# A change to a kernel

A Trainium2 kernel in raw Bass. Each change is traced through the code before it is run; then its result is given, and at the end why.

## The inputs

From the reference program:

~~~python
D_MODEL = 1024
BATCH = 1
SEQ = 1024
DEPTH = 1
GRID_W = 64
CTX_LEN = 256
D_MIX = D_MODEL
F_WIDTH = D_MIX // 4
N_FGROUPS = 4
FGROUP_DIM = F_WIDTH // N_FGROUPS
SSD_WIDTH = D_MIX - F_WIDTH
SSD_HEAD_DIM = 64
SSD_HEADS = SSD_WIDTH // SSD_HEAD_DIM
SSD_GROUPS = 4
HEADS_PER_GROUP = SSD_HEADS // SSD_GROUPS
D_STATE = 128
BC_WIDTH = SSD_GROUPS * D_STATE
CONV_DIM = SSD_WIDTH + 2 * BC_WIDTH
D_CONV = 7
CHUNK = 128
XBC_OFF = F_WIDTH + SSD_WIDTH
IN_WIDTH = XBC_OFF + CONV_DIM + 2 * SSD_HEADS
D_FF = -(-8 * D_MODEL // (3 * 256)) * 256
N_MOD = 6
EPS = 1e-6
DEPTH_2 = 2
N_MIXERS = 2
N_ATTN_LAYERS = (DEPTH_2 + 1) // 2
N_POOL_LAYERS = DEPTH_2 // 2
N_HEADS = 16
QK_NOPE_DIM = 64
QK_ROPE_DIM = 32
V_HEAD_DIM = 64
Q_LORA_RANK = 256
KV_LORA_RANK = 128
ROPE_THETA = 10000.0
Q_BLOCK = 128
POOL_WINDOWS = (2, 4, 8, 16)
N_POOL_GROUPS = 4
POOL_GROUP_DIM = D_MODEL // N_POOL_GROUPS
N_EXPERT_GROUPS = 8
EXPERTS_PER_GROUP = 8
TOP_K_IN_GROUP = 2
D_EXPERT = 256
LN_EPS = 1e-5
def setup_inputs(seed=0):
    out = dict(first_inputs(seed))
    for name, value in second_inputs(seed + 1).items():
        if name != "x":
            out[name + "_2"] = value
    return out
def setup_inputs(seed=0):
    import zlib
    import numpy as np
    out = dict(_drawn_inputs(seed))
    spreads = {}
    factors = {'ctx': 3.363,
     'b_ada': 2.746,
     'conv_b': 6.462,
     'd_skip': 7.714,
     'mla_q_norm_2': 8.0,
     'mla_kv_norm_2': 8.0,
     'pool_b_2': 3.255,
     'moe_b_grp_2': 21.82,
     'moe_b_exp_2': 24.087}
    for name, (base, spread) in spreads.items():
        noise = np.random.default_rng([zlib.crc32(name.encode()), seed]).standard_normal(out[name].shape)
        drawn = base * np.exp(spread * noise) if base else spread * noise
        out[name] = __import__('jax').numpy.asarray(drawn.astype(out[name].dtype))
    for name, factor in factors.items():
        out[name] = (out[name] * factor).astype(out[name].dtype)
    return out
~~~

## The kernel

This version passes the check below. Parts that the changes do not touch are left out, as marked.

~~~python
from contextlib import ExitStack
import numpy as np
import concourse.bass as bass
from concourse import mybir
F32 = mybir.dt.float32
F32R = mybir.dt.float32r
I32 = mybir.dt.int32
U32 = mybir.dt.uint32
BF16 = mybir.dt.bfloat16
ALU = mybir.AluOpType
ACT = mybir.ActivationFunctionType
AX = mybir.AxisListType
ds = bass.ds
P = 128
L = 1024
D = 1024
LC = 256
NT = L // P
# ... lines 19 to 51 left out
MAIN = sum(WINDOW_PASSES)
# ... lines 53 to 59 left out
C_ID, C_UP, C_LO, C_SUP, C_NEG, C_IOTA, C_TOK, C_CB, C_SB, C_FREQ = 0, 128, 256, 384, 512, 640, 768, 784, 912, 1040
# ... lines 61 to 120 left out
def keep_busy(pe, K, bank, count):
    for _ in range(count):
        pe.matmul(K.ps[bank][:, :], K.cst[:, C_ID:C_ID + P], K.cst[:, 0:512], start=True, stop=True)
# ... lines 124 to 126 left out
        def sb(n, s, d=F32):
            return ctx.enter_context(nc.sbuf_tensor("ada_" + n, s, d))
# ... lines 129 to 131 left out
        rows = sb("rows", [NCOL, P])
        mod = sb("mod", [P, 512])
        bada, both = K.XFc[:, :, :].rearrange("p a b -> p (a b)")[0:1, 0:2048], sb("both", [1, 2])
# ... lines 135 to 138 left out
        ss, rs, junk = sb("ss", [P, NTT]), sb("rs", [P, NTT]), sb("junk", [P, D])
        x_in = [K.sem(f"ada_x{t}") for t in range(NTT)]
        sq, var, root, inv, scaled_a, scaled_v, turned, out_a, out_v, ab = (
            K.sem("ada_" + n) for n in ("sq", "var", "root", "inv", "scaleda", "scaledv", "turned", "outa", "outv", "ab"))
        ones_ok, copied = K.sem("ada_ones"), K.sem("ada_copied")
# ... lines 144 to 152 left out
        ident = K.cst[:, C_ID:C_ID + P]
# ... lines 154 to 289 left out
    K.wz = flat[:, 0:6 * L].rearrange("p (k n) -> p k n", k=KD)
    K.wu = flat[:, 6 * L:8 * L].rearrange("p (k n) -> p k n", k=KD)
    K.late = [flat[:, 10 * L:12 * L], flat[:, 12 * L:14 * L]]
    K.z_in, K.u_in, K.dt_in, K.g_in = (K.sem("pj_" + n) for n in ("z_in", "u_in", "dt_in", "g_in"))
# ... lines 294 to 305 left out
    ps = K.ps
# ... lines 307 to 310 left out
        def sb(n, s, d=F32):
            return ctx.enter_context(nc.sbuf_tensor("pj_" + n, s, d))
# ... lines 313 to 348 left out
        modT, l_ok, one = sb("modT", [P, 16]), K.sem("pj_lok"), sb("one", [P, P])
# ... lines 350 to 354 left out
        ident = K.cst[:, C_ID:C_ID + P]
# ... lines 356 to 490 left out
                def pair(i, base, with_ctx):
                    for s in range(2):
                        if s == 1 and base == 0:
                            pe.wait_ge(v_join, len(V_JOINED))
                        pe.wait_ge(c_lo, i * 2 + (2 * base + s + 1))
                        pe.wait_ge(padded[s], i + base + 1)
                        for k in range(KD):
                            for w, high, n in ((w_hi, True, 0), (w_hi, False, 1), (w_lo, True, 2)):
                                for h in range(2):
                                    x = HH[h][:, k, :] if high else HL[:, k, h * 512:(h + 1) * 512]
                                    last = pe.matmul(ps[3 * s + h][:, :], w[s][:, k, :], x, start=k == 0 and n == 0, stop=k == KD - 1 and n == 2)
                                if with_ctx:
                                    x = HHc[:, k, :] if high else HLc[:, k, :]
                                    last = pe.matmul(ps[3 * s + 2][:, 0:LC], w[s][:, k, :], x, start=k == 0 and n == 0, stop=k == KD - 1 and n == 2)
                        last.then_inc(mm[s], 1)
# ... lines 506 to 726 left out
                def pair(i, base, with_ctx, more=True):
                    for s in range(2):
                        m = (i + base) * 2 + s
                        dve.wait_ge(padded[s], i + base + 2)
                        dve.wait_ge(silud[s], i + base + 1)
                        for tap in range(TAPS):
                            w = cw[:, ds(m, 1), tap]
                            if tap == 0:
                                last = dve.tensor_scalar(acc[s][:, :, :], pad[s][:, :, 0:ROW], w, cb[:, ds(m, 1)], ALU.mult, ALU.add)
                                if with_ctx:
                                    last = dve.tensor_scalar(accc[s][:, :], padc[s][:, 0:LC], w, cb[:, ds(m, 1)], ALU.mult, ALU.add)
                            else:
                                last = dve.scalar_tensor_tensor(out=acc[s][:, :, :], in0=pad[s][:, :, tap:tap + ROW], scalar=w,
                                                         in1=acc[s][:, :, :], op0=ALU.mult, op1=ALU.add)
                                if with_ctx:
                                    last = dve.scalar_tensor_tensor(out=accc[s][:, :], in0=padc[s][:, tap:tap + LC], scalar=w,
                                                             in1=accc[s][:, :], op0=ALU.mult, op1=ALU.add)
                            if tap == 2 and more:
                                dve.wait_ge(c_hi, i * 2 + (2 * base + s + 3))
                                dve.tensor_tensor(w_lo[s][:, :, :], wbuf[:, s, :, :], w_hi[s][:, :, :].bitcast(F32), ALU.subtract).then_inc(c_lo, 1)
                            if tap < TAPS - 1:
                                dve.drain()
                        last.then_inc(convd[s], 1)
# ... lines 750 to 755 left out
    XF, XFc, TOK, ps, cst = K.XF, K.XFc, K.TOK, K.ps, K.cst
    Y = XF[:, 0:6, :].rearrange("p a b -> p (a b)").rearrange("p (t n) -> p t n", n=SW)
    K.Y = Y
    ident = cst[:, C_ID:C_ID + P]
# ... lines 760 to 768 left out
        def sb(n, s, d=F32):
            return ctx.enter_context(nc.sbuf_tensor("sd_" + n, s, d))
        dt, cs, ecs, W, Eend = K.dt, K.cs, K.ecs, K.W, K.Eend
        E = [sb("E0", [P, NH, P])[:, :, :], xfc[:, 0:NH * P].rearrange("p (h q) -> p h q", q=P), sb("E2", [P, NH, P])[:, :, :]]
# ... lines 773 to 802 left out
        K.v_back, K.z_back = K.sem("sd_vback"), K.sem("sd_zback")
# ... lines 804 to 1006 left out
    Y, ZT, V, HT, X, ps = K.Y, K.ZT, K.V, K.HT, K.X, K.ps
    ident = K.cst[:, C_ID:C_ID + P]
# ... lines 1009 to 1011 left out
        def sb(n, s, d=F32):
            return ctx.enter_context(nc.sbuf_tensor("mo_" + n, s, d))
# ... lines 1014 to 1022 left out
        junk = sb("junk", [P, D])
# ... lines 1024 to 1029 left out
        K.x_out = [K.sem(f"mo_xout{t}") for t in range(NT)]
# ... lines 1031 to 1183 left out
                def norm(t):
                    dve.wait_ge(sq2, t + 1)
                    dve.tensor_scalar(st[:, 0, t:t + 1], st[:, 2, t:t + 1], 1.0 / D, EPS, ALU.mult, ALU.add).then_inc(var2, 1)
                    dve.wait_ge(rt2, t + 1)
                    dve.reciprocal(st[:, 1, t:t + 1], st[:, 1, t:t + 1]).then_inc(inv, 1)
                    dve.wait_ge(inv, t + 2)
                    dve.scalar_tensor_tensor(out=X[:, t, :], in0=X[:, t, :], scalar=st[:, 1, t:t + 1], in1=K.G1[:, :],
                                             op0=ALU.mult, op1=ALU.mult)
                    dve.drain()
                    dve.wait_ge(x_in[t % 2], 16 * (t // 2 + 1))
                    dve.tensor_tensor(X[:, t, :], X[:, t, :], xin[:, t % 2, :], ALU.add).then_inc(addd, 1)
# ... lines 1195 to 1221 left out
    ps, X = K.ps, K.X
    ident = K.cst[:, C_ID:C_ID + P]
# ... lines 1224 to 1226 left out
        def sb(n, s, d=F32):
            return ctx.enter_context(nc.sbuf_tensor("gu_" + n, s, d))
        with nc.sbuf_tensor("gu_er", [P, 8, 512], F32R, align_bytes=LINE) as under:
            er = under
        early = ctx.enter_context(nc.sbuf_tensor("gu_e", [P, 8, 512], F32, align_bytes=LINE))
# ... lines 1232 to 1239 left out
        sums, ms = sb("s", [P, 4, 4, P]), sb("ms", [P, 4, 512])
# ... lines 1241 to 1245 left out
        rows = [xreg_r[:, 4 * D + i * D:4 * D + (i + 1) * D] for i in range(4)]
# ... lines 1247 to 1257 left out
        K.gu_silud = silud
# ... lines 1259 to 1548 left out
    K.dn_raw = [xreg[:, 6 * D + s * D:6 * D + (s + 1) * D].rearrange("p (a n) -> p a n", n=512) for s in (2, 3, 0, 1)]
    K.dn_in = [K.sem(f"dn_r{s}") for s in range(NRAW)]
# ... lines 1551 to 1561 left out
def down(nc, K, A, xreg):
    ps, X = K.ps, K.X
# ... lines 1564 to 1566 left out
    with ExitStack() as ctx:
        def sb(n, s, d=F32):
            return ctx.enter_context(nc.sbuf_tensor("dn_" + n, s, d))
        ops = [sb(f"op{s}", [P, 4, 512], F32R) for s in range(NSLOT)]
        raw = K.dn_raw
        K.dn_extra = extra = sb("extra", [P, NRAW, 512])
        t1, t2 = sb("t1", [P, NPAIR, 512]), sb("t2", [P, NPAIR, 512])
        xin = sb("xin", [P, NX, D])
        sq, root, eps = sb("sq", [P, 2, NT]), sb("root", [P, NT]), sb("eps", [P, 1])
        junk = K.G1
# ... lines 1577 to 1581 left out
        formed, d_hi, d_lo, done, copied, post, ones, squared, total, rooted, gained, fin, mulled, mid_ok, mid_out = (
# ... lines 1583 to 1593 left out
        with nc.Block() as block:
# ... lines 1595 to 1632 left out
            def _(act):
# ... lines 1634 to 1651 left out
                def square(t, h, counted):
                    act.wait_ge(post, counted)
                    cols = slice(0, D) if h is None else slice(512 * h, 512 * (h + 1))
                    act.activation(junk[:, cols], X[:, t, cols], ACT.Square, accum_out=sq[:, h or 0, t:t + 1]).then_inc(squared, 1)
                    act.drain()
                def square_root(t):
                    if t >= 4:
                        act.wait_ge(total, t - 3)
                    act.activation(root[:, t:t + 1], sq[:, 0, t:t + 1], ACT.Sqrt, scale=1.0 / D, bias=eps[:, 0:1]).then_inc(rooted, 1)
# ... lines 1661 to 1678 left out
            def _(pool):
                pool.memset(eps[:, :], EPS).then_inc(ones, 1)
                def gain(t, h, counted):
                    pool.wait_ge(squared, counted)
                    cols = slice(0, D) if h is None else slice(512 * h, 512 * (h + 1))
                    pool.tensor_tensor(X[:, t, cols], X[:, t, cols], K.G2[:, cols], ALU.mult).then_inc(gained, 1)
# ... lines 1685 to 1691 left out
            def _(dve):
# ... lines 1693 to 1721 left out
                def finish(t):
                    dve.wait_ge(rooted, t + 1)
                    dve.reciprocal(root[:, t:t + 1], root[:, t:t + 1])
                    dve.drain()
                    dve.wait_ge(gained, t + 1 if t < 4 else t + 5)
                    dve.wait_ge(x_in[t % NX], 16 * (t // NX + 1))
                    dve.scalar_tensor_tensor(out=X[:, t, :], in0=X[:, t, :], scalar=root[:, t:t + 1], in1=xin[:, t % NX, :],
                                             op0=ALU.mult, op1=ALU.add).then_inc(fin, 1)
# ... lines 1730 to 1751 left out
def first_block(nc, K, A, lasting):
    K.midrow = nc.dram_tensor("midrow", [P, 7, NPAIR, 512], F32).ap()
    with ExitStack() as ctx, ExitStack() as x_ctx, ExitStack() as h_ctx:
        def right(stack, n, s, d=F32, line=32):
            return stack.enter_context(nc.sbuf_tensor(n, s, d, side="right", align_bytes=line))
        K.x_ss = right(ctx, "x_ss", [P, NT])
        K.G1, K.G2 = right(ctx, "G1", [P, D], line=LINE), right(ctx, "G2", [P, D])
        with ExitStack() as under:
            high = right(under, "x1r", [P, 10 * D], F32R)
        half = high[:, 0:KD * 512], high[:, NT * SW:NT * SW + KD * 512]
        K.HH = [h.rearrange("p (k n) -> p k n", k=KD) for h in half]
        K.HHc = high[:, KD * 512:KD * 512 + KD * LC].rearrange("p (k n) -> p k n", k=KD)
        xreg = right(x_ctx, "x1", [P, 10 * D])
        K.XC = xreg[:, :].rearrange("p (t n) -> p t n", n=D)
        K.X = K.XC[:, 0:NT, :]
        K.ZT = xreg[:, 0:NT * SW].rearrange("p (t n) -> p t n", n=SW)
        K.V = xreg[:, NT * SW:NT * SW + NT * 512].rearrange("p (t n) -> p t n", n=512)
        with ExitStack() as under:
            low = right(under, "h1r", [P, 10 * D], F32R)
        K.HL = low[:, 0:KD * L].rearrange("p (k t) -> p k t", t=L)
        K.HLc = low[:, KD * L:KD * L + KD * LC].rearrange("p (k t) -> p k t", t=LC)
        hreg = right(h_ctx, "h1", [P, 10 * D])
        K.HT = hreg[:, 0:KD * L].rearrange("p (k t) -> p k t", t=L)
        K.HTc = hreg[:, KD * L:KD * L + KD * LC].rearrange("p (k t) -> p k t", t=LC)
        K.TOK = hreg[:, :].rearrange("p (t n) -> p t n", n=SW + 512)
        K.hraw = hreg[:, :]
# ... lines 1778 to 1799 left out
        K.X = lasting.enter_context(nc.sbuf_tensor("x2", [P, NT, D], F32, align_bytes=LINE))[:, :, :]
# ... lines 1801 to 1807 left out
    K.wq_hi, K.wq_lo = ([[None, None] for s in range(2)] for n in range(2))
    K.wk_hi, K.wk_lo = [None, None], [None, None]
# ... lines 1810 to 1814 left out
        K.wk_hi[s], K.wk_lo[s] = place(2, 64), place(2, 64)
    K.CKV_hi, K.CKV_lo = place(1, L)[:, 0, :], place(1, L)[:, 0, :]
    K.CQ_hi = place(2, L)
# ... lines 1818 to 1840 left out
        last = pool.tensor_tensor(lo, x[:, :, :], hi.bitcast(F32), ALU.subtract)
    return last
def latents(nc, K, A):
    X, HT, ps, cst = K.X, K.HT, K.ps, K.cst
    ident = cst[:, C_ID:C_ID + P]
# ... lines 1846 to 1848 left out
    with ExitStack() as ctx:
        def sb(n, s, d=F32):
            return ctx.enter_context(nc.sbuf_tensor("la_" + n, s, d))
# ... lines 1852 to 1854 left out
        junk = sb("junk", [P, QL])
# ... lines 1856 to 1860 left out
        (w_in, p_in, pr, tr0, ev0, mm, ev, sq, var, rt, rc, nm, rope, sins, tr, eva, evv, vmm, ve, one) = (K.sem("la_" + n) for n in (
            "w_in", "p_in", "pr", "tr0", "ev0", "mm", "ev", "sq", "var", "rt", "rc", "nm", "rope", "sins", "tr", "eva", "evv", "vmm", "ve", "one"))
        src = [(T3, 0), (T3, 64), (KR, 0), (KR, 64), (lat, QL), (lat, 0), (lat, P)]
# ... lines 1864 to 1868 left out
        stored = K.sem("la_stored")
        with nc.Block() as block:
# ... lines 1871 to 1916 left out
            def _(act):
# ... lines 1918 to 1934 left out
                for n in range(0, NS, 2):
                    act.wait_ge(tr, n + 1)
                    to, rows, col = goes[n // 2]
# ... lines 1938 to 1957 left out
            def _(dve):
# ... lines 1959 to 2002 left out
                def evict(f):
                    n = 2 * f + 1
                    dve.wait_ge(tr, n + 1)
                    to, rows, col = goes[f]
# ... lines 2007 to 2039 left out
def attention(nc, K, A):
    ps, cst = K.ps, K.cst
    ident = cst[:, C_ID:C_ID + P]
# ... lines 2043 to 2045 left out
    with ExitStack() as ctx:
        def sb(n, s, d=F32):
            return ctx.enter_context(nc.sbuf_tensor("at_" + n, s, d))
# ... lines 2049 to 2056 left out
        sums, rs = sb("sums", [P, 2, NT, 2]), sb("rs", [P, 2, NT, 2])
# ... lines 2058 to 2061 left out
        def bank(n):
            return K.psum[:, 2 * (n % 2):2 * (n % 2) + 2, :].rearrange("p b n -> p (b n)")
# ... lines 2064 to 2068 left out
        with nc.Block() as block:
# ... lines 2070 to 2098 left out
            def _(pe):
# ... lines 2100 to 2109 left out
                def keys(n, p):
# ... lines 2111 to 2113 left out
                    for c in range(2):
                        cols = slice(c * 512, (c + 1) * 512)
# ... lines 2116 to 2118 left out
                def queries(n, p, w):
                    bank_free(n)
                    for c in range(2):
                        cols = slice(c * 512, (c + 1) * 512)
# ... lines 2123 to 2276 left out
def attention_output(nc, K, A, R):
    OF, X, ps, HT = K.HT, K.X, K.ps, K.VV
    ident = K.cst[:, C_ID:C_ID + P]
    NR = 8 + NE
    with ExitStack() as ctx:
        def sb(n, s, d=F32):
            return ctx.enter_context(nc.sbuf_tensor("ao_" + n, s, d))
# ... lines 2284 to 2292 left out
        (mm, done, gb_in, wr_in, var, root, rstd, normed, bd, turned, copied, lg, stored) = (K.sem("ao_" + n) for n in (
            "mm", "done", "gb_in", "wr_in", "var", "root", "rstd", "normed", "bd", "turned", "copied", "lg", "stored"))
        with nc.Block() as block:
# ... lines 2296 to 2314 left out
            def _(pe):
# ... lines 2316 to 2323 left out
                def logits(t):
# ... lines 2325 to 2327 left out
                    bank, at = R.place[t]
# ... lines 2329 to 2332 left out
                def products(t, h, k):
                    cols = slice(h * 512, (h + 1) * 512)
# ... lines 2335 to 2429 left out
        def sb(n, s, d=F32):
            return ctx.enter_context(nc.sbuf_tensor("mla_" + n, s, d))
# ... lines 2432 to 2435 left out
        K.CQ = ctx.enter_context(nc.sbuf_tensor("mla_CQ", [P, 2, L], F32, align_bytes=LINE))
        K.CKV = sb("CKV", [P, L])
        K.KT = [[sb(f"KT{s}{w}", [P, L]) for w in range(2)] for s in range(2)]
        K.CS = [sb(f"CS{w}", [P, L]) for w in range(2)]
        K.VV = sb("VV", [P, NT, D])
        K.wo_in = K.sem("mla_wo_in", lasting=True)
        pairs = ExitStack()
        K.wq = [[pairs.enter_context(nc.sbuf_tensor(f"mla_wq{s}{w}", [P, 2, P], F32, side="right")) for w in range(2)] for s in range(2)]
        K.wk = [pairs.enter_context(nc.sbuf_tensor(f"mla_wk{s}", [P, 2, 64], F32, side="right")) for s in range(2)]
# ... lines 2445 to 2450 left out
        K.WO = sb("WO", [P, KD, D])
# ... lines 2452 to 2454 left out
        K.routing = R = routing_buffers(nc, K, "ro0_", (6, 7, 0), ((0, 4), (4, NT - 1), (NT - 1, NT)))
        attention_output(nc, K, A, R)
def expert_weights(sp, K, A, layer, e, slot, sem):
    src = A["moe_w"][layer][ds(e, 1)].rearrange("e g p n -> p (e g) n")
# ... lines 2459 to 2479 left out
def load_piece(sp, K, A, layer, n, j, e, sem):
    src = A["moe_w"][layer][ds(e, 1)][:, n % GRANULES].rearrange("e p n -> p (e n)")
# ... lines 2482 to 2485 left out
def load_last_pieces(sp, K, A, layer, experts_of):
    for k in range(2):
        for j, e in enumerate(experts_of):
            src = A["moe_w"][layer][ds(e, 1)][:, LAST % GRANULES, :, k * D:(k + 1) * D].rearrange("e p n -> p (e n)")
# ... lines 2490 to 2494 left out
def routing_buffers(nc, K, tag, banks, calls):
# ... lines 2496 to 2499 left out
    def sb(n, s, d=F32):
        return R.ctx.enter_context(nc.sbuf_tensor(tag + n, s, d, side="right"))
# ... lines 2502 to 2515 left out
def choose_experts(dve, K, R, a, b):
# ... lines 2517 to 2519 left out
    bank, at = R.place[a]
# ... lines 2521 to 2558 left out
def routing(nc, K, A, layer, tag, R):
# ... lines 2560 to 2562 left out
    with ExitStack() as ctx:
        def sb(n, s, d=F32):
            return ctx.enter_context(nc.sbuf_tensor(tag + n, s, d))
# ... lines 2566 to 2571 left out
        one, before, code, numbers = (sb(n, [P, P], BF16) for n in ("one", "before", "code", "numbers"))
# ... lines 2573 to 2710 left out
def overflow_routing(nc, K, tag, R):
    ps, cst, F = K.ps, K.cst, K.F
    with ExitStack() as ctx:
        def sb(n, s, d=F32):
            return ctx.enter_context(nc.sbuf_tensor(tag + n, s, d))
# ... lines 2716 to 2796 left out
def ranked_experts(nc, K, A, layer, tag, ctx, E):
    ps, cst = K.ps, K.cst
    ident = cst[:, C_ID:C_ID + P]
# ... lines 2800 to 2814 left out
    def sb(n, s, d=F32):
        return ctx.enter_context(nc.sbuf_tensor(tag + n, s, d))
# ... lines 2817 to 2845 left out
    def gpsimd(pool):
        def rows(q):
# ... lines 2848 to 3014 left out
def experts(nc, K, A, layer, tag, first, count, w_in, w_base):
    ps, cst = K.ps, K.cst
    ident = cst[:, C_ID:C_ID + P]
# ... lines 3018 to 3199 left out
def moe(nc, K, A, layer, R, after):
    with ExitStack() as ctx:
        def sb(n, s, d=F32):
            return ctx.enter_context(nc.sbuf_tensor(f"moe{layer}_" + n, s, d, align_bytes=LINE))
# ... lines 3204 to 3222 left out
        with ExitStack() as under:
            for i in range(AT_TOP):
                K.place.append(under.enter_context(nc.sbuf_tensor(f"moe{layer}_top{i}", [P, PIECE], F32, side="right"))[:, :])
        E = Memory()
# ... lines 3227 to 3251 left out
def between_experts(nc, K, A, R, ctx, E):
    ps = K.ps
    ident = K.cst[:, C_ID:C_ID + P]
    NR = 8 + NE
    X, hr, NX, NN = K.X, K.hreg, 7, 3
    early, late = E.early, E.late
    def sb(n, s, d=F32):
        return ctx.enter_context(nc.sbuf_tensor("be_" + n, s, d))
# ... lines 3260 to 3264 left out
    junk = hr[:, 7 * D:8 * D]
# ... lines 3266 to 3270 left out
    eps = sb("eps", [P, 1])
    s1, m1, q1, d1, o1 = (sb(n, [P, NT]) for n in ("s1", "m1", "q1", "d1", "o1"))
    s2, t2, m2, q2, d2, o2 = (sb(n, [P, NT, k]) for n, k in (("s2", 2), ("t2", 1), ("m2", 1), ("q2", 1), ("d2", 1), ("o2", 1)))
    x_in = [K.sem(f"be_x{t}") for t in range(NT)]
    y_in = [K.sem(f"be_y{i}") for i in range(NX)]
# ... lines 3276 to 3279 left out
    def sync(sp):
        src = K.yrow.rearrange("(t p c) n -> t p c n", p=P, c=2)
        def load_x(t):
            sp.dma_start(X[:, t, :], K.xrow[t * P:(t + 1) * P, :]).then_inc(x_in[t], 16)
        def load_y(t):
            sp.dma_start(y[t % NX], src[t]).then_inc(y_in[t % NX], 16)
# ... lines 3286 to 3292 left out
        sp.wait_ge(E.multiplied, MAIN)
        for scattered, count in E.scattered:
            sp.wait_ge(scattered, count)
        load_y(0)
        sp.dma_start(ga, A["ln_g_2"][0, 1:2, :].to_broadcast([P, D])).then_inc(row_in, 16)
        sp.dma_start(c, A["ln_b_2"][0, 1:2, :].to_broadcast([P, D])).then_inc(row_in, 16)
        sp.dma_start(pb, A["pool_b_2"].to_broadcast([P, D])).then_inc(row_in, 16)
        sp.wait_ge(y_in[0], 16)
        for t in range(1, NT):
            load_x(t)
            if t >= NX:
                sp.wait_ge(summed, t - NX + 1)
            load_y(t)
            if t == 2:
                sp.dma_start(g2, A["ln_g_2"][1, 0:1, :].to_broadcast([P, D])).then_inc(gb_in, 16)
                sp.dma_start(b2, A["ln_b_2"][1, 0:1, :].to_broadcast([P, D])).then_inc(gb_in, 16)
# ... lines 3309 to 3311 left out
        for t in range(NT):
            sp.wait_ge(out, t + 1)
            sp.dma_start(K.xrow[t * P:(t + 1) * P, :], X[:, t, :]).then_inc(stored, 16)
            if t == NT - 4:
                sp.wait_ge(summed, NT)
# ... lines 3317 to 3322 left out
        sp.wait_ge(stored, 16 * NT)
    def gpsimd(pool):
        pool.memset(eps[:, :], LN_EPS).then_inc(ones, 1)
    def vector(dve):
        def total(t):
# ... lines 3328 to 3334 left out
            dve.tensor_single_scalar(m1[:, t:t + 1], s1[:, t:t + 1], -1.0 / D, ALU.mult).then_inc(summed, 1)
        def weights():
            dve.wait_ge(mix_in, 16 * 5)
            for g in range(4):
                for k in range(2):
                    last = dve.scalar_tensor_tensor(out=w[:, g, k, :], in0=w[:, g, k, :], scalar=K.cols[:, COL_LN + 2 * g + k:COL_LN + 2 * g + k + 1],
                                             in1=sc[:, g * 256:(g + 1) * 256], op0=ALU.mult, op1=ALU.mult)
            last.then_inc(ready, 1)
        def rows():
# ... lines 3344 to 3349 left out
        def first_scale(t):
            dve.wait_ge(root1, t + 1)
            dve.reciprocal(d1[:, t:t + 1], d1[:, t:t + 1])
            dve.drain()
            dve.tensor_tensor(o1[:, t:t + 1], m1[:, t:t + 1], d1[:, t:t + 1], ALU.mult).then_inc(scale1, 1)
# ... lines 3355 to 3359 left out
        def add(t):
            dve.wait_ge(mixed, t + 1)
            for h in range(2):
                half = X[:, t, h * 512:(h + 1) * 512]
                dve.scalar_tensor_tensor(out=half, in0=ps[2 + h][:, :], scalar=1.0, in1=half, op0=ALU.mult, op1=ALU.add, accum_out=s2[:, t, h:h + 1])
# ... lines 3365 to 3367 left out
            dve.tensor_single_scalar(m2[:, t, :], t2[:, t, :], -1.0 / D, ALU.mult).then_inc(added, 1)
# ... lines 3369 to 3373 left out
        def gain_and_bias(t):
            dve.wait_ge(norm2, t + 1)
            if t == 0:
                dve.wait_ge(gb_in, 32)
# ... lines 3378 to 3381 left out
        for u in range(NT + 2):
            if u < NT:
                total(u)
            if u == 0:
                rows()
# ... lines 3387 to 3400 left out
    def scalar(act):
        def gate(t):
            act.wait_ge(y_in[t % NX], 16 * (t // NX + 1))
            act.activation(y[t % NX][:, 0, :], y[t % NX][:, 0, :], ACT.Identity, scale=K.GT[:, 0, t:t + 1], bias=0.0).then_inc(gated, 1)
        def first_root(t):
            act.wait_ge(summed, t + 1)
            act.activation(junk, X[:, t, :], ACT.Square, bias=m1[:, t:t + 1], accum_out=q1[:, t:t + 1])
            act.drain()
            act.activation(d1[:, t:t + 1], q1[:, t:t + 1], ACT.Sqrt, scale=1.0 / D, bias=eps[:, 0:1]).then_inc(root1, 1)
        def first_norm(t):
# ... lines 3411 to 3414 left out
            act.activation(n_[t % NN], X[:, t, :], ACT.Identity, scale=d1[:, t:t + 1], bias=o1[:, t:t + 1]).then_inc(norm1, 1)
# ... lines 3416 to 3422 left out
        def second_root(t):
            act.wait_ge(added, t + 1)
            act.activation(junk, X[:, t, :], ACT.Square, bias=m2[:, t, :], accum_out=q2[:, t, :])
            act.drain()
            act.activation(d2[:, t, :], q2[:, t, :], ACT.Sqrt, scale=1.0 / D, bias=eps[:, 0:1]).then_inc(root2, 1)
        def second_norm(t):
            act.wait_ge(scale2, t + 1)
            act.activation(X[:, t, :], X[:, t, :], ACT.Identity, scale=d2[:, t, :], bias=o2[:, t, :]).then_inc(norm2, 1)
        def copy_turned(t):
            for h in range(2):
# ... lines 3433 to 3435 left out
                act.activation(xT[t % 2][:, 4 * h:4 * h + 4, :].rearrange("p k q -> p (k q)"), ps[6 + h][:, :], ACT.Copy).then_inc(copied, 1)
        act.activation(junk[:, 0:1], K.cst[:, C_IOTA:C_IOTA + 1], ACT.Sqrt)
        act.drain()
        act.wait_ge(ones, 1)
# ... lines 3440 to 3457 left out
    def tensor(pe):
        def pooling(t):
# ... lines 3460 to 3464 left out
            for k in range(KD):
                g, cols = k // 2, slice(k * P, (k + 1) * P)
                at = ps[k // 4][:, (k % 4) * P:(k % 4 + 1) * P]
                if t == 0:
                    last = pe.matmul(at, n_[0][:, cols], bands[:, g, P:2 * P], start=True, stop=True)
                else:
                    pe.matmul(at, n_[t % NN][:, cols], bands[:, g, 0:P], start=True, stop=False)
                    last = pe.matmul(at[:, 0:16], n_[(t - 1) % NN][:, cols], bands[:, g, 2 * P:], start=False, stop=True)
            last.then_inc(pooled, 1)
        def mix(t):
            if t == 0:
                pe.wait_ge(ready, 1)
            else:
                pe.wait_ge(added, t)
# ... lines 3479 to 3483 left out
                                         start=k == 0, stop=k == 1)
            last.then_inc(mixed, 1)
        def turn(t):
            pe.wait_ge(out, t + 1)
            if t >= 1:
                pe.wait_ge(copied, 2 * t)
            for h in range(2):
                for k in range(4):
                    last = pe.transpose(ps[6 + h][:, k * P:(k + 1) * P], X[:, t, (4 * h + k) * P:(4 * h + k + 1) * P], ident)
                last.then_inc(turned, 1)
        def logits(t):
            pe.wait_ge(copied, 2 * t + 2)
            if t == 0:
                pe.wait_ge(wr_in, 32)
            bank, at = R.place[t]
            for k in range(KD):
                last = pe.matmul(ps[bank][:, at * NR:(at + 1) * NR], xT[t % 2][:, k, :], wr[:, k, :], start=k == 0, stop=k == KD - 1)
            last.then_inc(lg, 1)
        pe.wait_ge(y_in[0], 16)
        keep_busy(pe, K, 0, 5)
        for u in range(NT + 2):
            if 1 <= u <= NT:
                mix(u - 1)
            if u >= 2:
                turn(u - 2)
            if u < NT:
                pooling(u)
            if u >= 2:
                logits(u - 2)
    return Programs(sync, gpsimd, tensor, scalar, vector)
def final_norm(nc, K, A, ctx, E):
# ... lines 3515 to 3617 stand in the diff
            dve.wait_ge(x_in[t], 16)
            dve.tensor_single_scalar(X[:, t, :], X[:, t, :], ALPHA, ALU.mult).then_inc(grown, 1)
        def add_first(t):
            dve.wait_ge(grown, GROWN.index(t) + 1)
            dve.wait_ge(y_in[t], 16)
# ... lines 3623 to 3753 stand in the diff
    K.clear()
    with nc.sbuf_tensor("hregr", [P, 9 * D], F32R, align_bytes=LINE) as under:
        K.spare_rows = under[:, 8 * D:].rearrange("p (k q) -> p k q", q=P)
    K.hreg = lasting.enter_context(nc.sbuf_tensor("hreg", [P, 9 * D], F32, align_bytes=LINE))[:, :]
    K.HT = K.hreg[:, 0:KD * L].rearrange("p (k t) -> p k t", t=L)
    with ExitStack() as ctx:
        def sb(n, s, d=F32):
            return ctx.enter_context(nc.sbuf_tensor(n, s, d))
        K.GT = sb("GT", [P, 2, NT])
        K.EO, K.ORD = sb("EO", [1, OVER + 1], I32), sb("ORD", [1, NE], I32)
        K.SIDX, K.GIDX = sb("SIDX", [P, NB], I32), sb("GIDX", [P, NB], I32)
        with nc.sbuf_tensor("moe_ring", [P, IN_RING, PIECE], F32, align_bytes=LINE) as under:
            K.weights = under
        K.place = ring_places(K)
        K.known = [[K.sem(f"moe{layer}_known{g}", lasting=True) for g in range(len(KNOWN))] for layer in range(2)]
        mla(nc, K, A)
        def mixer_and_norms(ctx, E):
            K.routing = routing_buffers(nc, K, "ro1_", (4, 5), ((0, 4), (4, NT)))
            return between_experts(nc, K, A, K.routing, ctx, E)
        def last_norm(ctx, E):
            return final_norm(nc, K, A, ctx, E)
        moe(nc, K, A, 0, K.routing, mixer_and_norms)
        K.clear()
        moe(nc, K, A, 1, K.routing, last_norm)
class Memory:
    pass
def semaphore_pool(nc):
    held = []
    def sem(name, lasting=False):
        s = nc.alloc_semaphore(name=name)
        if not lasting:
            held.append(s)
        return s
# ... lines 3787 to 3791 left out
def build(nc, A):
    with ExitStack() as ctx:
        def sb(n, s, d=F32):
            return ctx.enter_context(nc.sbuf_tensor(n, s, d))
        K = Memory()
        K.sem, K.clear = semaphore_pool(nc)
        K.psum = ctx.enter_context(nc.psum_tensor("psum", [P, 8, 512], F32))
        K.ps = [K.psum[:, i, :] for i in range(8)]
        K.cst = sb("cst", [P, C_W])
        K.cols = sb("cols", [P, NCOL])
# ... lines 3802 to 3807 left out
_INS = ["x", "c", "ctx", "c_ctx", "w_ada", "b_ada", "g_pre_mix", "g_post_mix", "g_pre_ffn", "g_post_ffn", "w_in", "conv_w",
        "conv_b", "dt_bias", "a_log", "d_skip", "g_ssd", "w_out", "w_gate", "w_up", "w_down", "positions_2", "ln_g_2",
        "ln_b_2", "mla_w_in_2", "mla_q_norm_2", "mla_w_uq_2", "mla_kv_norm_2", "mla_w_ukv_2", "mla_w_o_2",
# ... lines 3811 to 3833 left out
~~~

## The check

Each version is built for the chip and then run in the instruction-level simulator with its race detector on. The run must end, and the outputs must be finite and agree with the reference within bounds. A version can fail by a data race, a semaphore race, a deadlock, NaN or inf, wrong values, a read of memory that it has not written, or a refusal by the build. The simulator fills memory that was never written with NaN and refuses most reads of bytes that still belong to an earlier tile.

## Change 1, to the kernel above

~~~diff
--- before.py
+++ after.py
@@ -3515,103 +3515,103 @@
     X, ps = K.X, K.ps
     def sb(n, s, d=F32):
         return ctx.enter_context(nc.sbuf_tensor("fn_" + n, s, d))
-    g, b = E.early[:, 0:D], E.early[:, D:2 * D]
+    g, b, rows = E.early[:, 0:D], E.early[:, D:2 * D], E.early[0:1, 2 * D:4 * D]
     y = [place.rearrange("p (c n) -> p c n", c=2) for place in E.late]
-    eps = sb("eps", [P, 1])
-    junk = [K.hreg[:, 7 * D:8 * D], K.hreg[:, 4 * D:5 * D]]
-    ON_PE = (1, 5, 3)
-    GROWN = (2, 0, 4, 7, 6)
-    MEANS = (0, 1, 4, 5, 2, 7, 3, 6)
-    ROOTS = (0, 4, 1, 5, 7, 2, 3, 6)
-    SCALES = (0, 1, 4, 5, 7, 3, 2, 6)
-    NORMS = (0, 1, 4, 5, "7a", "7b", 3, 2, 6)
-    GAINS = (0, 4, 1, 5, 3, 2)
-    LAST_TILE = 7
+    eps, one = sb("eps", [P, 1]), sb("one", [1, P])
+    junk = [K.hreg[:, n * D:(n + 1) * D] for n in range(4)]
+    ON_PE = (1, 2, 5, 7, 3)
+    GROWN = (6, 4, 0)
+    MEANS = (0, 1, 4, 2, 6, 5, 7, 3)
+    FORMED_BY_PE = (1, 2, 5, 7, 3)
+    SQUARES = (0, 1, 4, 2, 6, 7, 5, 3)
+    ROOTS = (0, 1, 2, 4, 6, 7, 5, 3)
+    CENTRED = (0, 1, 4, 2, 6, 5, 7, 3)
+    LAST_TILE = 3
+    BANKS = {1: 2, 2: 6, 5: 4, 7: 0, 3: 2}
     ident = K.cst[:, C_ID:C_ID + P]
-    gates_on = K.hreg[:, 6 * D:7 * D].rearrange("p (t k n) -> p t k n", k=2, n=P)
+    gates_on = K.hreg[:, 5 * D + 768:7 * D].rearrange("p (t k n) -> p t k n", k=2, n=P)
     factor_on = K.hreg[:, 5 * D:5 * D + P]
-    s1, m1, q1, d1, o1 = (sb(n, [P, NT]) for n in ("s1", "m1", "q1", "d1", "o1"))
+    s1, m1, q1, d1 = (sb(n, [P, NT]) for n in ("s1", "m1", "q1", "d1"))
     x_in, y_in = ([K.sem(f"fn_{n}{t}") for t in range(NT)] for n in ("x", "y"))
-    y0_second_in, gb_in, ones, summed, root, scale, normed, gained, out, out_pool, stored, formed, added, taken, grown = (K.sem("fn_" + n) for n in (
-        "y0_second", "gb_in", "ones", "summed", "root", "scale", "normed", "gained", "out", "out_pool", "stored", "formed", "added", "taken", "grown"))
+    rows_in, rows_mm, rows_ok, ones, averaged, squared, root, centred, out, stored, formed, added, summed, grown = (K.sem("fn_" + n) for n in (
+        "rows_in", "rows_mm", "rows_ok", "ones", "averaged", "squared", "root", "centred", "out", "stored", "formed", "added", "summed", "grown"))
+    def pair(n):
+        return K.psum[:, n:n + 2, :].rearrange("p a n -> p (a n)")
     def bank(t):
-        return K.psum[:, 2 * (t // 2):2 * (t // 2) + 2, :].rearrange("p a n -> p (a n)")
+        return pair(BANKS[t])
     def half(h):
         return slice(512 * h, 512 * (h + 1))
     def sync(sp):
         src = K.yrow.rearrange("(t p c) n -> t p c n", p=P, c=2)
         def load_x(t):
             sp.dma_start(X[:, t, :], K.xrow[t * P:(t + 1) * P, :]).then_inc(x_in[t], 16)
-        def load_y(t):
-            sp.dma_start(y[t], src[t]).then_inc(y_in[t], 16)
-        def store(t, done, count):
-            sp.wait_ge(done, count)
+        def store(t, count):
+            sp.wait_ge(out, count)
             sp.dma_start(A["out"][t * P:(t + 1) * P, :], X[:, t, :]).then_inc(stored, 16)
-        def store_half(t, h, done, count):
-            sp.wait_ge(done, count)
-            sp.dma_start(A["out"][t * P:(t + 1) * P, half(h)], X[:, t, half(h)]).then_inc(stored, 16)
         sp.wait_ge(E.multiplied, E.before_last)
-        for t in (2, 3, 4):
+        sp.dma_start(rows[:, 0:D], A["ln_g_2"][1, 1:2, :]).then_inc(rows_in, 16)
+        sp.dma_start(rows[:, D:2 * D], A["ln_b_2"][1, 1:2, :]).then_inc(rows_in, 16)
+        for t in range(2, NT):
             load_x(t)
         sp.wait_ge(E.x_read, E.windows)
-        for t in (0, 1):
+        for t in range(2):
             load_x(t)
         sp.wait_ge(E.multiplied, MAIN)
         for scattered, count in E.scattered:
             sp.wait_ge(scattered, count)
-        for k, landed_y in enumerate((y_in[0], y0_second_in)):
-            sp.dma_start(y[0][:, k, :], src[0][:, k, :]).then_inc(landed_y, 16)
-        load_y(1)
-        load_y(4)
-        load_x(7)
-        load_x(5)
-        load_y(5)
-        load_y(2)
-        load_y(7)
-        sp.dma_start(g, A["ln_g_2"][1, 1:2, :].to_broadcast([P, D])).then_inc(gb_in, 16)
-        sp.dma_start(b, A["ln_b_2"][1, 1:2, :].to_broadcast([P, D])).then_inc(gb_in, 16)
-        load_y(3)
-        load_x(6)
-        load_y(6)
-        store(0, out_pool, 1)
-        store(4, out_pool, 2)
-        store(1, out_pool, 3)
-        store(5, out_pool, 4)
-        store_half(7, 0, out, 1)
-        store(3, out_pool, 5)
-        store(6, out, 2)
-        store(2, out_pool, 6)
-        store_half(7, 1, out, 3)
+        for t in (0, 1, 4, 2, 6, 5, 7, 3):
+            sp.dma_start(y[t], src[t]).then_inc(y_in[t], 16)
+        store(0, 1)
+        store(2, 2)
+        store(6, 3)
+        store(4, 4)
+        store(1, 5)
+        store(7, 6)
+        store(5, 7)
+        for h in range(2):
+            sp.wait_ge(out, 8 + h)
+            sp.dma_start(A["out"][LAST_TILE * P:(LAST_TILE + 1) * P, half(h)], X[:, LAST_TILE, half(h)]).then_inc(stored, 16)
         sp.wait_ge(stored, 16 * (NT + 1))
     def gpsimd(pool):
+        pool.memset(one[:, :], 1.0).then_inc(ones, 1)
         pool.memset(eps[:, :], LN_EPS).then_inc(ones, 1)
-        pool.wait_ge(gb_in, 32)
-        for n, t in enumerate(GAINS):
-            pool.wait_ge(gained, n + 1)
-            pool.tensor_tensor(X[:, t, :], X[:, t, :], b, ALU.add).then_inc(out_pool, 1)
     def tensor(pe):
+        def spread(n, bank_at):
+            for h in range(2):
+                last = pe.matmul(ps[bank_at + h][:, :], one[:, :], rows[:, n * D + 512 * h:n * D + 512 * (h + 1)], start=True, stop=True)
+            last.then_inc(rows_mm, 1)
         def product_x(t):
             pe.wait_ge(x_in[t], 16)
             for h in range(2):
                 pe.matmul(bank(t)[:, half(h)], factor_on, X[:, t, half(h)], start=True, stop=False)
         def products_y(t):
+            n = ON_PE.index(t)
             pe.wait_ge(y_in[t], 16)
             for h in range(2):
-                pe.matmul(bank(t)[:, half(h)], gates_on[:, t // 2, 0, :], y[t][:, 0, half(h)], start=False, stop=False)
-                last = pe.matmul(bank(t)[:, half(h)], gates_on[:, t // 2, 1, :], y[t][:, 1, half(h)], start=False, stop=True)
+                pe.matmul(bank(t)[:, half(h)], gates_on[:, n, 0, :], y[t][:, 0, half(h)], start=False, stop=False)
+                last = pe.matmul(bank(t)[:, half(h)], gates_on[:, n, 1, :], y[t][:, 1, half(h)], start=False, stop=True)
             last.then_inc(added, 1)
+        pe.wait_ge(rows_in, 32)
+        pe.wait_ge(ones, 2)
+        spread(0, BANKS[5])
+        spread(1, BANKS[7])
+        for copied in E.results_copied:
+            pe.wait_ge(copied, MAIN)
         pe.wait_ge(formed, 1)
         product_x(1)
-        for copied in E.results_copied:
-            pe.wait_ge(copied, MAIN)
+        product_x(2)
+        pe.wait_ge(formed, 2)
+        products_y(1)
+        pe.wait_ge(rows_ok, 1)
+        product_x(5)
+        products_y(2)
+        pe.wait_ge(rows_ok, 2)
+        product_x(7)
+        products_y(5)
+        products_y(7)
+        pe.wait_ge(centred, CENTRED.index(1) + 1)
+        pe.wait_ge(squared, SQUARES.index(1) + 1)
         product_x(3)
-        pe.wait_ge(formed, 2)
-        keep_busy(pe, K, 7, 2)
-        products_y(1)
-        keep_busy(pe, K, 7, 1)
-        product_x(5)
-        products_y(5)
-        keep_busy(pe, K, 7, 7)
         products_y(3)
     def vector(dve):
         def grow(t):
@@ -3623,131 +3623,116 @@
             dve.scalar_tensor_tensor(out=X[:, t, :], in0=y[t][:, 0, :], scalar=K.GT[:, 0, t:t + 1], in1=X[:, t, :],
                                      op0=ALU.mult, op1=ALU.add)
         def add_second(t):
-            if t == 0:
-                dve.wait_ge(y0_second_in, 16)
             dve.drain()
             dve.scalar_tensor_tensor(out=X[:, t, :], in0=y[t][:, 1, :], scalar=K.GT[:, 1, t:t + 1], in1=X[:, t, :],
                                      op0=ALU.mult, op1=ALU.add, accum_out=s1[:, t:t + 1])
         def mean(t):
             if t in ON_PE:
-                dve.wait_ge(taken, ON_PE.index(t) + 1)
+                dve.wait_ge(summed, FORMED_BY_PE.index(t) + 1)
             else:
                 dve.drain()
-            dve.tensor_single_scalar(m1[:, t:t + 1], s1[:, t:t + 1], -1.0 / D, ALU.mult).then_inc(summed, 1)
-        def scales(t):
+            dve.tensor_single_scalar(m1[:, t:t + 1], s1[:, t:t + 1], -1.0 / D, ALU.mult).then_inc(averaged, 1)
+        def centre(t):
+            if t == 0:
+                dve.wait_ge(rows_ok, 2)
+            dve.drain()
+            dve.scalar_tensor_tensor(out=y[t][:, 0, :], in0=bank(t) if t in ON_PE else X[:, t, :], scalar=m1[:, t:t + 1], in1=g,
+                                     op0=ALU.add, op1=ALU.mult).then_inc(centred, 1)
+        def scale(t):
             dve.wait_ge(root, ROOTS.index(t) + 1)
             dve.reciprocal(d1[:, t:t + 1], d1[:, t:t + 1])
+        def finish(t, cols):
             dve.drain()
-            dve.tensor_tensor(o1[:, t:t + 1], m1[:, t:t + 1], d1[:, t:t + 1], ALU.mult).then_inc(scale, 1)
-        def gain(t):
-            dve.wait_ge(normed, NORMS.index(t) + 1)
-            return dve.tensor_tensor(X[:, t, :], X[:, t, :], g, ALU.mult)
-        def bias(t):
-            dve.drain()
-            dve.tensor_tensor(X[:, t, :], X[:, t, :], b, ALU.add).then_inc(out, 1)
-        def gain_half(t, h):
-            dve.wait_ge(normed, NORMS.index(f"{t}{'ab'[h]}") + 1)
-            dve.tensor_tensor(X[:, t, half(h)], X[:, t, half(h)], g[:, half(h)], ALU.mult)
-        def bias_half(t, h):
-            dve.drain()
-            dve.tensor_tensor(X[:, t, half(h)], X[:, t, half(h)], b[:, half(h)], ALU.add).then_inc(out, 1)
-        grow(2)
+            dve.scalar_tensor_tensor(out=X[:, t, cols], in0=y[t][:, 0, cols], scalar=d1[:, t:t + 1], in1=b[:, cols],
+                                     op0=ALU.mult, op1=ALU.add).then_inc(out, 1)
+        whole = slice(0, D)
+        grow(6)
+        grow(4)
         grow(0)
         add_first(0)
         add_second(0)
-        grow(4)
         mean(0)
-        scales(0)
+        centre(0)
+        scale(0)
         add_first(4)
+        finish(0, whole)
         add_second(4)
         mean(1)
-        grow(7)
         mean(4)
-        scales(1)
-        scales(4)
-        add_first(2)
-        add_second(2)
+        centre(1)
+        add_first(6)
+        centre(4)
+        add_second(6)
+        mean(2)
+        mean(6)
+        centre(2)
+        centre(6)
         mean(5)
-        add_first(7)
-        mean(2)
-        add_second(7)
-        dve.wait_ge(gb_in, 32)
-        gain(0).then_inc(gained, 1)
+        scale(2)
+        scale(1)
+        scale(4)
+        finish(2, whole)
+        scale(6)
+        centre(5)
         mean(7)
-        gain(4).then_inc(gained, 1)
-        scales(5)
-        gain(1).then_inc(gained, 1)
-        grow(6)
-        gain(5).then_inc(gained, 1)
-        scales(7)
+        finish(6, whole)
+        finish(4, whole)
+        finish(1, whole)
+        scale(7)
+        centre(7)
+        scale(5)
+        finish(7, whole)
         mean(3)
-        add_first(6)
-        add_second(6)
-        scales(3)
-        scales(2)
-        mean(6)
-        gain_half(7, 0)
-        gain(3).then_inc(gained, 1)
-        bias_half(7, 0)
-        scales(6)
-        gain_half(7, 1)
-        gain(2).then_inc(gained, 1)
-        gain(6)
-        bias(6)
-        bias_half(7, 1)
+        finish(5, whole)
+        centre(3)
+        scale(3)
+        finish(3, half(0))
+        finish(3, half(1))
     def scalar(act):
-        def take(t):
+        writes = iter(range(16))
+        def sums(t):
             act.wait_ge(added, ON_PE.index(t) + 1)
-            act.activation(X[:, t, :], bank(t), ACT.Identity, accum_out=s1[:, t:t + 1]).then_inc(taken, 1)
+            act.activation(junk[next(writes) % 4], bank(t), ACT.Identity, accum_out=s1[:, t:t + 1]).then_inc(summed, 1)
         def squares(t):
-            act.wait_ge(summed, MEANS.index(t) + 1)
-            act.activation(junk[MEANS.index(t) % 2], X[:, t, :], ACT.Square, bias=m1[:, t:t + 1], accum_out=q1[:, t:t + 1])
+            act.wait_ge(averaged, MEANS.index(t) + 1)
+            act.activation(junk[next(writes) % 4], bank(t) if t in ON_PE else X[:, t, :], ACT.Square, bias=m1[:, t:t + 1],
+                           accum_out=q1[:, t:t + 1]).then_inc(squared, 1)
         def square_root(t):
             act.drain()
             act.activation(d1[:, t:t + 1], q1[:, t:t + 1], ACT.Sqrt, scale=1.0 / D, bias=eps[:, 0:1]).then_inc(root, 1)
-        def norm(t):
-            act.wait_ge(scale, SCALES.index(t) + 1)
-            act.activation(X[:, t, :], X[:, t, :], ACT.Identity, scale=d1[:, t:t + 1], bias=o1[:, t:t + 1]).then_inc(normed, 1)
-        def norm_half(t, h):
-            act.wait_ge(scale, SCALES.index(t) + 1)
-            act.activation(X[:, t, half(h)], X[:, t, half(h)], ACT.Identity, scale=d1[:, t:t + 1], bias=o1[:, t:t + 1]).then_inc(normed, 1)
         act.wait_ge(E.turned, 2 * MAIN)
         act.activation(factor_on, ident, ACT.Copy, scale=ALPHA).then_inc(formed, 1)
-        for t in ON_PE:
+        for n, t in enumerate(ON_PE):
             for k in range(2):
-                last = act.activation(gates_on[:, t // 2, k, :], ident, ACT.Identity, scale=K.GT[:, k, t:t + 1], bias=0.0)
+                last = act.activation(gates_on[:, n, k, :], ident, ACT.Identity, scale=K.GT[:, k, t:t + 1], bias=0.0)
         last.then_inc(formed, 1)
-        act.activation(junk[0][:, 0:1], K.cst[:, C_IOTA:C_IOTA + 1], ACT.Sqrt)
+        act.activation(junk[3][:, 0:1], K.cst[:, C_IOTA:C_IOTA + 1], ACT.Sqrt)
         act.drain()
-        act.wait_ge(ones, 1)
+        act.wait_ge(ones, 2)
+        for n, (row, bank_at) in enumerate(((g, BANKS[5]), (b, BANKS[7]))):
+            act.wait_ge(rows_mm, n + 1)
+            act.activation(row, pair(bank_at), ACT.Copy).then_inc(rows_ok, 1)
         squares(0)
         square_root(0)
-        norm(0)
-        take(1)
+        sums(1)
         squares(1)
         squares(4)
+        sums(2)
+        square_root(1)
+        squares(2)
+        sums(5)
+        square_root(2)
         square_root(4)
-        square_root(1)
-        norm(1)
-        take(5)
+        squares(6)
+        square_root(6)
+        sums(7)
+        squares(7)
+        square_root(7)
         squares(5)
-        squares(2)
-        norm(4)
         square_root(5)
-        squares(7)
-        norm(5)
-        square_root(7)
-        square_root(2)
-        take(3)
-        norm_half(7, 0)
+        sums(3)
         squares(3)
         square_root(3)
-        norm_half(7, 1)
-        norm(3)
-        squares(6)
-        square_root(6)
-        norm(2)
-        norm(6)
     return Programs(sync, gpsimd, tensor, scalar, vector)
 def second_block(nc, K, A, lasting):
     K.yrow = nc.dram_tensor("yrow", [2 * L, D], F32).ap()
~~~

### Trace

1. The diff, in order; all of it lies in `final_norm`.
- Buffers: `rows` = `E.early[0:1, 2D:4D]`, `one` [1,128], four `junk` slices over `hreg[0:4D]`, `gates_on` = `hreg[5D+768:7D]`, new order tuples, `BANKS`, semaphores `rows_in, rows_mm, rows_ok, averaged, squared, centred`.
- sync: two row DMAs, new load order, nine stores on `out`.
- gpsimd: two memsets on `ones`.
- tensor: `spread` into banks 4-5 and 0-1; five tiles on PE.
- vector: `centre`, `scale`, `finish`, new order.
- scalar: copies of `g` and `b` out of PSUM, `sums`, `squares` reading PSUM.

2. Shapes and operands. `gates_on` spans 2048−768 = 1280 columns = 5×2×128, matching five `ON_PE` tiles. `factor_on` ends at 5D+128, below 5D+768. `spread` has lhsT [1,128], rhs [1,512] and an output of one bank. `centre` has one PSUM tensor input; its scalar and `g` are in SBUF. The width of `E.early` is set in lines left out.

3. `ones`. Both memsets add 1; PE and ScalarE both wait for 2, so only the full count passes. `rows_in` is waited at 32 for two DMAs, also the full count.

4. `added` and `summed`. PE issues `products_y` for 1, 2, 5, 7, 3, equal to `ON_PE`. ScalarE issues `sums` for 1, 2, 5, 7, 3, equal to `FORMED_BY_PE`. `mean(7)` waits for 4 and `mean(3)` for 5.

5. `averaged`, `squared`, `root`, `grown`.
- Means are issued 0, 1, 4, 2, 6, 5, 7, 3 = `MEANS`.
- Squares are issued 0, 1, 4, 2, 6, 7, 5, 3 = `SQUARES`.
- Roots are issued 0, 1, 2, 4, 6, 7, 5, 3 = `ROOTS`.
- Grows are issued 6, 4, 0 = `GROWN`.

6. `centred`. Centres are issued 0, 1, 4, 2, 6, 5, 7, 3 = `CENTRED`. `product_x(3)` reuses banks 2-3 of tile 1 after `centred` ≥ 2 and `squared` ≥ 2, both tile 1's. `sums(1)` precedes both through `summed` and `averaged`, which frees that pair.

7. `out` and the stores. Finishes run 0, 2, 6, 4, 1, 7, 5, 3a, 3b, giving counts 1 to 9. The stores wait (0,1), (2,2), (6,3), (4,4), (1,5), (7,6), (5,7), then 8 and 9. Nine stores give 144 = 16×(NT+1).

8. Can the programs block each other? ScalarE raises `formed` to 2 before it waits on `rows_mm`, and `spread` needs only `rows_in` and `ones`.
- `squares(0)` needs mean 0 and `scale(0)` then gets root 0.
- `sums(1)` lets mean 1 and mean 4 run; `squares(1)`, `squares(4)`, `sums(2)` and root 1 follow.
- mean 2 needs `summed` 2, then `squares(2)` and `sums(5)` run, and mean 5 gets `summed` 3.
- Roots 2, 4 and 6 follow, feeding `scale(2)`, `scale(4)` and `scale(6)`; `scale(1)` needs only root 1.
- `sums(7)` comes after root 6 and feeds mean 7; `squares(7)` feeds `scale(7)`, and root 5 feeds `scale(5)`.
- `sums(3)` needs PE past `centred` 2, reached long before.
No cycle forms.

9. Same-engine order on VectorE. `finish` and `centre` open with `dve.drain()`, which covers the `reciprocal` into `d1`, the write of `m1`, and the `y[t][:, 0]` written by `centre`. `finish(t)` overwrites `X[:, t]`; `scale(t)` has waited on `root`, which follows `squares(t)` behind `act.drain()`. For PE tiles `product_x` and `products_y` finish before `added`, which precedes `summed`, so `centre` may overwrite `y[t]`.

10. The `junk` rotation: is a slice rewritten with no drain between? Writes, with drains marked: sq0→0, drain, sums1→1, sq1→2, sq4→3, sums2→0, drain, sq2→1, sums5→2, drain, drain, sq6→3, drain, sums7→0, sq7→1, drain, sq5→2, drain, sums3→3, sq3→0. Each slice's reuse has a drain in between.

11. Banks 4-5 and 0-1 after the copies. `product_x(5)` waits `rows_ok` 1 (the copy of `g` from 4-5), and `product_x(7)` waits `rows_ok` 2 (the copy of `b` from 0-1). `centre(0)` waits for 2 before reading `g`, ahead of every `finish` that reads `b`.

12. Does `spread` meet the expert phase's PSUM results? It stands before `for copied in E.results_copied: pe.wait_ge(copied, MAIN)`. The passing code ran only `product_x(1)` ahead of that wait, into banks 0-1 (`2 * (1 // 2)` = 0). `spread(0, BANKS[5])` now writes banks 4-5 ahead of it. Which banks hold the last expert results is in lines left out. The same holds for whether `E.early[2D:4D]` and `hreg[0:4D]` are free when first written.

13. New access pattern: PE tiles are no longer taken into `X`; both engines read `bank(t)` directly. ScalarE reads it in `squares(t)` after `act.wait_ge(averaged, MEANS.index(t) + 1)`. VectorE reads it in `centre(t)` after only `dve.drain()`. Is there any order between the two reads?

14. Tile 3 by hand. `mean(3)` raises `averaged` to 8. ScalarE, idle after `sums(3)`, starts `squares(3)` on banks 2-3, 1024 columns. VectorE runs `finish(5, whole)`, then `centre(3)` on banks 2-3. Nothing between them waits on `squared`; the first wait tied to `squares(3)` is `root` in `scale(3)`, after the read. `squares(3)` waits on nothing from `centre(3)`.

15. Tile 1, the earliest case. `mean(1)` raises `averaged` to 2 and `squares(1)` starts reading banks 2-3. VectorE next runs `mean(4)` (a drain and a [128,1] operation) and then `centre(1)`, a drain and a read of banks 2-3 over all 128 partitions. Its last cross-engine wait was `summed` ≥ 1, raised by `sums(1)`, which precedes `squares(1)`. The two reads are unordered and, after so short a gap, overlap in time.

16. Is read against read harmful? The Trainium skill, PSUM — Partial Sum Buffer, states that two engines on one bank and quadrant at once raise `PSUM_COLLISION`, a ScalarE read against a VectorE read included, and that colliding readers mostly get wrong data. Its rule is to guard by bank with a semaphore. `squared` is waited only by PE, and `centred` likewise, so neither guards this pair.

17. The other PE tiles.
- Tile 2 (banks 6-7): `centre(2)` follows mean 2 and mean 6 with no wait on `squares(2)`; unordered.
- Tile 5 (banks 4-5): `centre(5)` follows `scale(6)` (`root` 5), while `squares(5)` comes later on ScalarE after `averaged` 7, raised by `mean(7)`. That mean is issued after `centre(5)`, and its increment covers VectorE's earlier instructions; ordered.
- Tile 7 (banks 0-1): `centre(7)` follows `scale(7)`, whose root comes after `squares(7)`; ordered.

18. Weighing. Counts, store order, bank reuse and the arithmetic (x+m)·g·d+b all agree with the printed lines, and no deadlock forms. The early `spread` of step 12 is a possible conflict on unseen lines. The printed lines leave ScalarE and VectorE reading the same PSUM banks with no semaphore between them, first at tile 1, `squares(1)` against `centre(1)` on banks 2-3, and again at tiles 2 and 3. The missing order holds on every schedule; the doubt is whether the detector counts read against read as a bank conflict. The forecast is a data race as a PSUM bank conflict.

Verdict before the run: it fails with a data race (chance of passing: 40 in 100).

### Result

The version failed with a data race.

~~~text
PsumBankConflict: PSUM bank conflict (core 0): DVE READ(psum) and the earlier Activation READ(psum) both use PSUM bank 2, partitions 0-31, and nothing orders them: the earlier instruction is Activation instruction #1450 and engine DVE is only synchronized with Activation instructions through #1449.
Prior Instruction I-29795 : ACT Activation wait:S[fn_averaged]>=2 out=[dt.float32@hreg_set+2048:[[9216, 128], [1, 1024]], dt.float32@fn_q1_set+1:[[8, 128], [1, 1]]] in=[dt.float32@psum_set+1024:[[4096, 128], [1, 1024]], dt.float32@fn_m1_set+1:[[8, 128], [1, 1]], 1, 0] func=ActivationFunctionType.Square  update:S[fn_squared]++1
Current Instruction I-30123 : DVE TensorScalarPtr out=[dt.float32@moe_ring_set+2048:[[26624, 128], [1, 1024]]] in=[dt.float32@psum_set+1024:[[4096, 128], [1, 1024]], dt.float32@fn_m1_set+1:[[8, 128], [1, 1]], dt.float32@moe_ring_set+8192:[[26624, 128], [1, 1024]]] op0=AluOpType.add reverse0=False op1=AluOpType.mult reverse1=False apply_transpose=False is_tensor_scalar_addr=False is_scalar_tensor_tensor=True is_tensor_tensor_scan=False negate_second_output=False  update:S[fn_centred]++1
~~~

## Trying a fix

Steps 13 to 17 found this: Activation #1450 is `squares(1)` and the DVE read is `centre(1)`, both in bank 2, with DVE synchronized only through #1449. A `squared` wait in `centre` mends every PE tile; `mean(7)` must precede `centre(5)`, since `squares(7)` stands before `squares(5)`.

~~~diff
--- before.py
+++ after.py
@@ -3636,4 +3636,6 @@
             if t == 0:
                 dve.wait_ge(rows_ok, 2)
+            if t in ON_PE:
+                dve.wait_ge(squared, SQUARES.index(t) + 1)
             dve.drain()
             dve.scalar_tensor_tensor(out=y[t][:, 0, :], in0=bank(t) if t in ON_PE else X[:, t, :], scalar=m1[:, t:t + 1], in1=g,
@@ -3674,6 +3676,6 @@
         finish(2, whole)
         scale(6)
+        mean(7)
         centre(5)
-        mean(7)
         finish(6, whole)
         finish(4, whole)
~~~

Tiles 1, 2, 5, 7 and 3 now wait for `squared` 2, 4, 7, 6 and 8 before VectorE reads their banks. Means and centres keep their tuple orders. The new risk is a deadlock at tile 5; with `mean(7)` ahead, `sums(7)` needs only root 6, so `squares(7)` and `squares(5)` can run. The early `spread` and the reused regions rest on lines left out and could hide a second fault, though the run got past them. Chance of passing: 85 in 100.

The patched version passed the check.

The run confirms the wait and the move of `mean(7)` together; the hunks were not tried apart, and the patched version was not run on a chip. It cures the fault and keeps both engines' direct reads, giving up their overlap. At tile 7 the wait adds nothing: `scale(7)` already waited on `root`. The forecast's "`sums(7)` needs only root 6" is false: it also waits `added` ≥ 4.

## Why change 1 failed

The Trainium skill, PSUM — Partial Sum Buffer, decides the case: a ScalarE read and a VectorE read of one bank and quadrant at the same time collide, though neither writes. Before the change, `take` alone read each PE tile's bank and copied it into `X`; every later read of the tile was from SBUF. By the same page, reads that overlapped on a chip would raise `PSUM_COLLISION` and mostly return wrong data; this case was not run on one.

The trace in hindsight. Steps 15 and 16 decided it, and both hold: they give the pair, the last wait before it and the rule for reads. The result settles step 18's doubt: the detector counts two unordered reads as a bank conflict. Step 15's overlap in time is not shown; the run reports only the missing order. Step 12 rested on left-out lines; the patched version leaves `spread` as it was and passes, so the check found no conflict there. The failing run stopped before it could judge tiles 2 and 3 or the pair at tile 5 (steps 14 and 17). The patched version orders all of them, with `mean(7)` moved so that tile 5's wait can be met.

To carry over. When a change drops the copy out of PSUM and lets ScalarE and VectorE both read the matmul result in place, check for each bank and quadrant that both read that a semaphore orders one read after the other; a shared upstream wait releases both readers and orders neither.
